# A change to a kernel

A Trainium2 kernel in raw Bass. Each change is traced through the code before it is run; then its result is given, and at the end why.

## The inputs

From the reference program:

~~~python
D_MODEL = 1024
BATCH = 1
SEQ = 128
DEPTH = 1
DEC_BATCH = 1
DEC_SEQ = 512
PAST_LEN = 128
GRID_W = 64
D_RNN = 1024
RNN_HEADS = 16
RNN_HB = D_RNN // RNN_HEADS
CONV_W = 4
RG_C = 8.0
D_POOL = 512
POOL_WINDOWS = (2, 4, 8, 16)
POOL_GROUPS = 4
POOL_GW = D_POOL // POOL_GROUPS
D_IN = 2 * D_RNN + D_POOL + 2 * D_MODEL
PEER_HEADS = 8
PEER_DKEY = 256
PEER_DHALF = PEER_DKEY // 2
N_KEYS = 128
N_EXPERTS = N_KEYS * N_KEYS
PEER_TOPK = 16
PEER_BLOCK = 128
EPS = 1e-6
POS_BASE = 10000.0
kernel_name = 'hybrid_rglru_pool_peer_flow_step'
_drawn_inputs = setup_inputs
def setup_inputs(seed: int = 0) -> dict:
    key = jax.random.key(seed)
    ks = jax.random.split(key, 32)
    f32 = jnp.float32
    def nrm(k, shape, scale):
        return jax.random.normal(k, shape, f32) * scale
    a8 = jax.random.uniform(ks[14], (DEPTH, 2, D_RNN), f32, 0.9, 0.999)
    sig = a8 ** (1.0 / RG_C)
    rg_lambda = jnp.log(sig) - jnp.log1p(-sig)
    return {
        'x_prompt': nrm(ks[0], (BATCH, SEQ, D_MODEL), 1.0),
        'x_sample': nrm(ks[1], (DEC_BATCH, DEC_SEQ, D_MODEL), 1.0),
        'state_rglru': nrm(ks[2], (DEC_BATCH, DEPTH, 2, D_RNN), 0.5),
        'c': nrm(ks[3], (DEC_BATCH, D_MODEL), 1.0),
        'c_ctx': nrm(ks[4], (D_MODEL,), 1.0),
        'norm1_g': 1.0 + nrm(ks[5], (DEPTH, D_MODEL), 0.02),
        'norm2_g': 1.0 + nrm(ks[6], (DEPTH, D_MODEL), 0.02),
        'w_mod': nrm(ks[7], (DEPTH, D_MODEL, 6 * D_MODEL), D_MODEL ** -0.5),
        'b_mod': nrm(ks[8], (DEPTH, 6 * D_MODEL), 0.01),
        'w_in': nrm(ks[9], (DEPTH, D_MODEL, D_IN), D_MODEL ** -0.5),
        'conv_w': nrm(ks[10], (DEPTH, CONV_W, D_RNN), CONV_W ** -0.5),
        'conv_b': nrm(ks[11], (DEPTH, D_RNN), 0.01),
        'rg_wa': nrm(ks[12], (DEPTH, 2, RNN_HEADS, RNN_HB, RNN_HB), RNN_HB ** -0.5),
        'rg_ba': nrm(ks[13], (DEPTH, 2, D_RNN), 0.01),
        'rg_wx': nrm(ks[15], (DEPTH, 2, RNN_HEADS, RNN_HB, RNN_HB), RNN_HB ** -0.5),
        'rg_bx': nrm(ks[16], (DEPTH, 2, D_RNN), 0.01),
        'rg_lambda': rg_lambda,
        'w_up_rnn': nrm(ks[17], (DEPTH, D_RNN, D_MODEL), D_RNN ** -0.5),
        'pool_w': nrm(ks[18], (DEPTH, POOL_GROUPS, POOL_GW, POOL_GW), POOL_GW ** -0.5),
        'pool_b': nrm(ks[19], (DEPTH, D_POOL), 0.01),
        'pool_scale': 1.0 + nrm(ks[20], (DEPTH, D_POOL), 0.02),
        'w_up_pool': nrm(ks[21], (DEPTH, D_POOL, D_MODEL), D_POOL ** -0.5),
        'w_o': nrm(ks[22], (DEPTH, D_MODEL, D_MODEL), D_MODEL ** -0.5),
        'peer_wq': nrm(ks[23], (DEPTH, D_MODEL, PEER_HEADS * PEER_DKEY), D_MODEL ** -0.5),
        'peer_keys': nrm(ks[24], (DEPTH, PEER_HEADS, 2, N_KEYS, PEER_DHALF), PEER_DHALF ** -0.5),
        'peer_u': nrm(ks[25], (DEPTH, N_EXPERTS, D_MODEL), D_MODEL ** -0.5),
        'peer_v': nrm(ks[26], (DEPTH, N_EXPERTS, D_MODEL), 1.0),
        'final_g': 1.0 + nrm(ks[27], (D_MODEL,), 0.02),
    }
def setup_inputs(seed=0):
    import zlib
    import numpy as np
    out = dict(_drawn_inputs(seed))
    spreads = {}
    factors = {'rg_ba': 32.162,
     'rg_bx': 16.334,
     'pool_b': 4.361,
     'pool_scale': 3.482,
     'final_g': 29.426,
     'conv_b': 2.73}
    for name, (base, spread) in spreads.items():
        noise = np.random.default_rng([zlib.crc32(name.encode()), seed]).standard_normal(out[name].shape)
        drawn = base * np.exp(spread * noise) if base else spread * noise
        out[name] = __import__('jax').numpy.asarray(drawn.astype(out[name].dtype))
    for name, factor in factors.items():
        out[name] = (out[name] * factor).astype(out[name].dtype)
    return out
~~~

## The kernel

This version passes the check below. Parts that the changes do not touch are left out, as marked.

~~~python
import concourse.bass as bass
from concourse import mybir
D = 1024
KC = D // 128
TA, TB = 128, 512
T = TA + TB
HALF = T // 2
NT = T // 128
HEADS, TOPK, NKEY = 8, 16, 128
SLOTS = HEADS * TOPK
EPS = 1e-6
RAW, SPL, SBANKS = 4, 2, 2
GAP = 3
W = TA + GAP + TB + 1
WH = W // 2
PADX = 16
PW = PADX + TA + PADX + TB + PADX
BIG = -3.0e38
UR, VR = 8, 4
KS = 32
TD = TB - KS
# ... lines 22 to 28 stand in the diff
    0, 8, 16, 64, 96, 104, 120, 136, 152, 156, 160, 168, 184)
NB = 112
NE = 128
B_U, B_V = NB, NB + NE
def products():
    out = [("xp", 0), ("yr", 0), ("xp", 1), ("yr", 1), ("xp", 2), ("gb", 0), ("xp", 3), ("gb", 1), ("xr", 0), ("xr", 1)]
    for m in range(KC):
        out += beside(m)
    out += [("ga", m) for m in range(2, 6)]
    for m in range(KC):
        out.append(("upr", m))
        if m + 6 < KC:
            out.append(("ga", m + 6))
    return out + [("wo", m) for m in range(KC)] + [("wq", m) for m in range(16)]
def beside(m):
    if m == 0:
        return [("xr", 2), ("ga", 0), ("ga", 1), ("upp", 0)]
    if m < 6:
        return [("xr", m + 2), ("yr", m + 1), ("gb", m + 1), ("upp", m)]
    return [("yr", 7), ("gb", 7)] if m == 6 else [("upp", 6), ("upp", 7)]
def after(name, m):
    if name == "ga":
        return [14 + m] if m >= 2 else []
    if name == "upr":
        return [22 + m]
    if name == "wo":
        return [30 + 2 * m, 31 + 2 * m] if m < 2 else [32 + m]
    return []
def stream():
    out = [("mod", m) for m in range(RAW)]
    for name, m in products():
        out.append((name, m))
        out += [("mod", n) for n in after(name, m)]
        if (name, m) == ("wq", 1):
            out += [("mod", 40 + n) for n in range(8)]
    return out
G = {p: n for n, p in enumerate(products())}
POS = {p: n for n, p in enumerate(stream())}
def dram_block(name, m):
    if name == "mod":
# ... lines 69 to 82 left out
class Chain:
# ... lines 84 to 96 left out
    def wait(self):
        if isinstance(self.base, int):
# ... lines 99 to 104 left out
def build(nc, xT, posT, cT, vecs_d, iota_d, invc_d, gw_d, pw_d, keys_d, wblk, ublk, u_tab, v_tab, ident_d, iota128_d, gel_d, gate_d, yT, st_out):
# ... lines 106 to 121 left out
    rowsX = sb("rowsX", [128, UR - VR, D])
# ... lines 123 to 132 left out
    vecs = sb("vecs", [128, V_END])
# ... lines 134 to 194 left out
    i16 = sb("i16", [128, 3, 2, SLOTS], u32)
# ... lines 196 to 198 left out
    i1b = sb("i1b", [128, 2, SLOTS // 2], bf16)
    ab = sb("ab", [128, 2, SLOTS // 2], u32)
    abf = sb("abf", [128, 2, SLOTS // 2])
    CI = sb("CI", [128, 3, SLOTS], u32)
    oh = sb("oh", [128, 2, SLOTS // 2 * TOPK], bf16)
# ... lines 204 to 206 left out
    keysel = sb("keysel", [128, 2, NT * SLOTS])
    SC = sb("SC", [128, NT * SLOTS])
    SC2 = sb("SC2", [128, NG - SLOTS])
    htok = sb("htok", [128, D])
    htok2 = sb("htok2", [128, D])
    gel = sb("gel", [128, 2, TD])
    den = sb("den", [128, NT * HEADS])
    E = sb("E", [128, NG], u32)
    Eg = sb("Eg", [128, 2, 12], u32)
    actv = sb("actv", [128, NG])
    wgt = sb("wgt", [128, NG])
    rows = sb("rows", [128, VR, D])
# ... lines 219 to 223 left out
    acc, acc2 = htok, htok2
# ... lines 225 to 229 left out
    def row(n):
        return rows[:, n, :] if n < VR else rowsX[:, n - VR, :]
    names = ("x_ld x_pk x_up c_ld pos_ld small_ld keys_ld x_sv x_re tb_ready x_ready ones_ready csig_ready c_ready sq_done sq_used ms_ready std_ready norm_t "
             "hF_ready hi_ready lo_ready prod_done xpp_ready pooled_ready poolmm_done py_ready sp_e sp_ready "
             "conv_done gates_done sig_done gates_act dir_done a_ready merged_ready score_done S_ready "
             "head_done scm_ready exp_ready tr_done htok_ready e_ready row_free act_ready gel_ready acc_ready "
# ... lines 236 to 247 left out
    row_ld = [sem(f"row_ld{j}") for j in range(UR)]
    block = nc.Block().__enter__()
    crow = gygb[0:2, :, :].rearrange("p k t -> p (k t)")[:, 0:16 * 128]
    def col(j):
        return vecs[:, j:j + 1]
    def vcol(j, n=1):
        return vecs[:, ds(j, n)]
# ... lines 255 to 273 left out
    def _(sp_):
        sp_.dma_start(cvec[:, :], cT).then_inc(s["c_ld"], 16)
        sp_.dma_start(vecs[:, :], vecs_d).then_inc(s["c_ld"], 16)
# ... lines 277 to 305 left out
        with sp_.Fori(0, NE // RAW) as i:
# ... lines 307 to 310 left out
        def value_block(i, j):
            sp_.wait_ge(raw_used[j], i + B_V // RAW - 1)
            sp_.dma_start(raw[:, j, :], v_tab[ds(i * (RAW * 128) + j * 128, 128), :]).then_inc(raw_ld[j], 16)
# ... lines 314 to 316 left out
        def gate_rows(i, half, n):
            sp_.dma_start(gates4[half][:, :, :, :].rearrange("p c n t -> p c (n t)"),
                          gate_out[0:6, :, ds(i * 8 + n, 4), :].rearrange("c p n t -> p c (n t)")).then_inc(gt_ld[half], 16)
        sp_.wait_ge(s["row_free"], NG + UR)
# ... lines 321 to 337 left out
        def eight_blocks(i):
            for half in range(2):
                sp_.wait_ge(s["wf_ready"], i * 8 + (half * 4 - 4))
                gate_rows(i, half, 4 * half)
                for j in range(RAW):
                    value_block(i * 2 + half, j)
                    sp_.wait_ge(s["wf_ready"], i * 8 + (half * 4 + j - 3))
                    gate_block(i * 2 + half, j)
        with sp_.Fori(1, NE // 16) as i:
            eight_blocks(i)
        sp_.wait_ge(s["x_pk"], 16)
        sp_.dma_start(x2[:, :, :], x_park).then_inc(s["x_up"], 16)
        with sp_.Fori(NE // 16, NE // 8) as i:
            eight_blocks(i)
        sp_.wait_ge(s["st_ready"], 1)
        sp_.dma_start(st_out, stfin[:, :, :]).then_inc(s["st_st"], 16)
        sp_.wait_ge(s["y_ready"], KC)
        sp_.dma_start(yT, hs[:, :, :]).then_inc(s["y_st"], 16)
        sp_.wait_ge(s["st_st"], 16)
        sp_.wait_ge(s["y_st"], 16)
    @block.gpsimd
    def _(pool):
        def high_of(name, m):
            g, n = G[name, m], POS[name, m]
            pool.wait_ge(raw_ld[n % RAW], n // RAW * 16 + 16)
            pool.tensor_copy(wHi[:, g % 2, :], raw[:, n % RAW, :]).then_inc(s["hi_first"], 1)
        def low_of(name, m):
            g, r, kk = G[name, m], POS[name, m] % RAW, 512 if name == "upp" else D
            if g < 2:
                pool.wait_ge(s["hi_first"], g + 1)
            else:
                pool.wait_ge(s["w_hi"], g + 1)
            pool.tensor_tensor(wLo[:, g % 2, 0:kk], raw[:, r, 0:kk], wHi[:, g % 2, 0:kk].bitcast(f32),
                               ALU.subtract).then_inc(raw_used[r], 1)
        def low(i, per, n):
            pool.wait_ge(s["w_hi"], i * per + (P_U + n + 1))
            pool.tensor_tensor(wLo[:, n % 2, :], raw[:, n % 4, :], wHi[:, n % 2, :].bitcast(f32),
                               ALU.subtract).then_inc(raw_used[n % 4], 1)
        for name, m in products():
            if G[name, m] < 2:
                high_of(name, m)
            low_of(name, m)
        def indices(i, per, col, buf, at, n, count, last=True):
            pool.tensor_copy(Eg[:, buf, at:at + n], E[:, ds(col, n)]).then_inc(s["eg_ready"], 1)
            if last:
                hold(pool, s["eg_ready"], i * per + count, s["pool_held"])
        def gather(i, per, free, n, buf, at, tab):
            hold(pool, s["row_free"], i * per + free, s["pool_held"])
# ... lines 386 to 416 stand in the diff
                    if g % 4 == 3:
                        gather(i, 20, NG + UR - VR + v + 2, (v + 1) % VR, half, 8 + g // 4, v_tab)
    @block.tensor
    def _(pe):
        def cols(t2, k, h):
            return t2[:, k, h * HALF:(h + 1) * HALF]
        def product(name, m, hi, lo, kk=KC, settled=None):
            g = G[name, m]
            used(pe, name, m)
            if g >= 2:
                pe.wait_ge(psum_free[g % 2], g // 2)
            for k in range(kk):
                st = (k == 0)
                if settled is not None:
                    pe.wait_ge(s["lo_ready"], settled + k + 1)
                for a, (w_, xs) in enumerate(((wHi, (hi, lo)), (wLo, (hi,)))):
                    for b, x_ in enumerate(xs):
                        for h in range(2):
                            last = nc.tensor.matmul(P[g % 2][:, h, 0:HALF], w_[:, g % 2, k * 128:(k + 1) * 128],
                                                    cols(x_, k, h), start=(st and a == 0 and b == 0),
                                                    stop=(k == kk - 1 and a == 1))
            last.then_inc(s["prod_done"], 1)
        def norm_sum(n):
            pe.wait_ge(s["sq_used"], (n + 1) * KC)
            for h in range(2):
                last = nc.tensor.matmul(P[2][:, h, 0:HALF], ones[:, :], rstd[:, h * HALF:(h + 1) * HALF],
                                        start=True, stop=True)
            last.then_inc(s["sum_done"], 1)
        def modulation(m):
            n = POS["mod", m]
            pe.wait_ge(raw_ld[n % RAW], n // RAW * 16 + 16)
            for k in range(KC):
                last = nc.tensor.matmul(P[3][:, MODB(m), MODC + m * 2:MODC + m * 2 + 2], raw[:, n % RAW, k * 128:(k + 1) * 128],
                                        cvec[:, 2 * k:2 * k + 2], start=(k == 0), stop=(k == KC - 1))
            last.then_inc(raw_used[n % RAW], 1)
        def pool_matmul(m):
            pe.wait_ge(s["pooled_ready"], m + 1)
            if m > 0:
                pe.wait_ge(s["py_ready"], m)
            for h in range(2):
                last = nc.tensor.matmul(P[2][:, h, 0:HALF], poolw[:, m, :], pooled[:, h * HALF:(h + 1) * HALF],
                                        start=True, stop=True)
            last.then_inc(s["poolmm_done"], 1)
        def modulation_rows(r):
            if r < 2:
# ... lines 462 to 479 left out
        for half in range(2):
            pe.wait_ge(s["crow_ready"], half + 1)
            for m in range(8 * half, 8 * half + 8):
# ... lines 483 to 559 left out
                c0, c1 = ((0, TA), (TA, C0))[n]
                last = nc.tensor.transpose(P[2 + n][0:c1 - c0, k // 4, (k % 4) * 128:(k % 4 + 1) * 128],
                                           hs[:, k, c0:c1], ident[:, :])
            last.then_inc(s["tr_done"], 1)
        product("wq", 0, hHi, hLo, settled=S_H2)
        token_rows(0)
        for i in range(4):
            for j in range(4):
                if i * 4 + j < 15:
                    product("wq", i * 4 + j + 1, hHi, hLo)
                if i * 4 + j == 0:
                    token_rows(1)
                scores(i, j)
        pe.wait_ge(psum_free[0], N_PAIR)
        def expert_scores(i, n0, j):
            pe.wait_ge(raw_used[j], i + (B_U + n0) // 4)
            pe.wait_ge(s["gel_free"], i * 4 + (n0 + j + 1))
            for k in range(KC):
                for a, (w_, xs) in enumerate(((wHi, (hHi, hLo)), (wLo, (hHi,)))):
                    for b, x_ in enumerate(xs):
                        last = nc.tensor.matmul(P[0][:, j % 2, 0:TD], w_[:, j % 2, k * 128:(k + 1) * 128],
                                                x_[:, k, C0:T], start=(k == 0 and a == 0 and b == 0),
                                                stop=(k == KC - 1 and a == 1))
            last.then_inc(s["prod_done"], 1)
        with pe.Fori(0, U1 // 4 - 1) as i:
            for j in range(4):
                expert_scores(i, 0, j)
        pe.wait_ge(s["sm_ready"], 1)
        for t in range(4):
            for dst, src in ((P[1][:, 0, :], keysel[:, 0, :]), (P[1][:, 1, :], keysel[:, 1, :]), (P[3][:, 0, :], SC)):
                last = nc.tensor.transpose(dst[:, t * 128:(t + 1) * 128], src[:, (t + 1) * 128:(t + 2) * 128],
                                           ident[:, :])
        last.then_inc(s["tr2_done"], 1)
        for j in range(4):
            expert_scores(U1 // 4 - 1, 0, j)
        def gates_of(i, j):
            for q in range(2):
                pe.wait_ge(s["oh_ready"], i * 8 + (j * 2 + q + 1))
                pe.wait_ge(s["bank_free"], i * 8 + (j * 2 + q + 1))
                for n in range(4):
# ... lines 600 to 609 stand in the diff
            for k in ((4, 5, 6, 7, 2, 3, 0, 1) if first else range(KC)):
                if first and k == 2:
                    pe.wait_ge(s["bank_free"], 2 + 2 * U2)
                if first and k == 0:
                    pe.wait_ge(s["gel_free"], 2 + NE)
                for a, (w_, xs) in enumerate(((wHi, (wfHi, wfLo)), (wLo, (wfHi,)))):
                    for b, x_ in enumerate(xs):
                        last = nc.tensor.matmul(P[k // 2][:, k % 2, 0:TD], w_[:, j % 2, k * 128:(k + 1) * 128],
                                                x_[j % 2][:, :], start=(first and a == 0 and b == 0),
                                                stop=(final and a == 1))
            last.then_inc(s["prod_done"], 1)
        for j in range(4):
            values(0, j, first=(j == 0))
        with pe.Fori(1, NE // 4 - 1) as i:
            for j in range(4):
                values(i, j)
        for j in range(4):
            values(NE // 4 - 1, j, final=(j == 3))
        pe.wait_ge(s["acc_ready"], 1)
        pe.wait_ge(s["x3_ready"], 1)
        for k in range(KC):
            last = nc.tensor.transpose(P[0][:, k // 4, (k % 4) * 128:(k % 4 + 1) * 128],
                                       acc[:, k * 128:(k + 1) * 128], ident[:, :])
        pe.wait_ge(s["same_ready"], 1)
        for k in range(KC):
            last = nc.tensor.matmul(P[1][:, 0, k * KS:(k + 1) * KS], acc2[:, k * 128:(k + 1) * 128], same[:, :],
                                    start=True, stop=True)
        last.then_inc(s["accT_done"], 1)
        norm_sum(2)
    @block.scalar
    def _(act):
        def actf(out, in_, f, **kw):
            return nc.scalar.activation(out, in_, f, **kw)
        def squares(n):
            for k in range(KC):
                c = n * KC + k
                if n == 1:
                    split(G["wo", k] + 2)
                    evicted(act, "wo", k)
                if c >= 2:
# ... lines 650 to 662 left out
        def his(n0, n, dst, src, ready, r0):
            with act.Fori(0, n) as k:
                act.wait_ge(ready, k + (r0 + 1))
                actf(dst[:, ds(k, 1), :], src[:, ds(k, 1), :], ACT.Copy).then_inc(s["hi_ready"], 1)
        def normed(n, scl, sh0):
            act.wait_ge(s["ms_ready"], n + 1)
            actf(rstd[:, :], rstd[:, :], ACT.Sqrt).then_inc(s["std_ready"], 1)
            if scl is None:
                return
            act.wait_ge(s["mod_ready"], n + 1)
            with act.Fori(0, KC) as k:
# ... lines 674 to 825 left out
        def token_rows(n):
            act.wait_ge(s["tr_done"], n + 1)
            if n == 0:
                last = actf(htok[:, :].rearrange("p (h n) -> p h n", h=2), P[2][:, :, :], ACT.Copy)
            else:
                for g in range(128 // KS):
                    last = actf(htok2[g * KS:(g + 1) * KS, :].rearrange("p (h n) -> p h n", h=2), P[3][0:KS, :, :], ACT.Copy)
            last.then_inc(s["htok_ready"], 1)
        q_out(0)
        token_rows(0)
        for j in range(16):
            if j < 15:
                q_out(j + 1)
            if j == 0:
                token_rows(1)
            s_out(j)
        def gelu_out(i, n0, j):
            h = j % 2
            jj = (j + 2) % 4
            w_hi(i * 4 + (P_U + n0 + j + 2), jj, i + ((B_U + n0 + j + 2) // 4), h)
            act.wait_ge(s["prod_done"], i * 4 + (P_U + n0 + j + 1))
            if not (isinstance(i, int) and i * 4 + n0 + j < 2):
                act.wait_ge(gel_st[h], i * 32 + (n0 + j) // 2 * 16)
            actf(gel[:, h, :], P[0][:, h, 0:TD], ACT.Gelu_apprx_tanh).then_inc(s["gel_free"], 1)
            act.wait_ge(s["gel_free"], i * 4 + (n0 + j + 3))
            act.dma_start(gel_d[ds(i * 4 + (n0 + j), 1), :, 0:TD].rearrange("a p n -> (a p) n"), gel[:, h, :]
                          ).then_inc(gel_st[h], 16)
        for j in range(4):
            gelu_out(0, 0, j)
        with act.Fori(1, U1 // 4 - 2) as i:
            for j in range(4):
                gelu_out(i, 0, j)
        act.wait_ge(s["scm_ready"], 1)
        actf(SC[:, :], SCm, ACT.Exp).then_inc(s["exp_ready"], 1)
        for j in range(8):
            gelu_out(U1 // 4 - 2 + j // 4, 0, j % 4)
        def value_halves(i, j):
            if not (isinstance(i, int) and j < 2):
                w_hi(i * 4 + (P_V + j), j, i + B_V // 4, j % 2)
            act.wait_ge(s["wf_ready"], i * 4 + (j + 1))
# ... lines 866 to 878 stand in the diff
                act.sem_inc(s["act_held"], 1)
            with act.Fori(0, 2) as i:
                for j in range(4):
                    gate_block(i + (t * 4 + half * 2), j, half, i * 32 + j * 8)
            act.wait_ge(s["bank_free"], t * 32 + (half * 16 + 18))
            act.dma_start(gate_in[ds(t * 2 + half, 1), :, :].rearrange("a p m -> (a p) m"),
                          stage[:, half, :, :].rearrange("p n t -> p (n t)")).then_inc(gate_st[half], 16)
        gates_out(0, 0)
        gates_out(0, 1)
        with act.Fori(1, 3) as t:
            gates_out(t, 0)
            gates_out(t, 1)
        for half in range(2):
            act.wait_ge(gate_st[half], 3 * 16)
            for b in range(KEPT // 8):
                n = 3 * 16 + half * (KEPT // 8) + b
                gate_block(n // 4, n % 4, half, b * 8)
        act.wait_ge(s["act_ready"], 1)
        actf(wgt[:, :], actv[:, :], ACT.Gelu_apprx_tanh).then_inc(s["gel_ready"], 1)
        for j in range(1, 4):
            value_halves(0, j)
        with act.Fori(1, NE // 4) as i:
            for j in range(4):
                value_halves(i, j)
        act.wait_ge(s["x3_ready"], 2)
        squares(2)
        normed(2, None, 0)
    @block.vector
    def _(dve):
        V = nc.vector
        ch = Chain(dve, s["dve_c"], s["dve_held"])
        def los(n0, n, dst, hi, src):
            with dve.Fori(0, n) as k:
                dve.wait_ge(s["hi_ready"], k + (n0 + 1))
                V.tensor_tensor(dst[:, ds(k, 1), :], src[:, ds(k, 1), :], hi[:, ds(k, 1), :].bitcast(f32),
                                ALU.subtract).then_inc(s["lo_ready"], 1)
        def mods(m0, cnt):
            if m0:
                used(dve, "mod", m0 + cnt - 1)
            else:
                dve.wait_ge(s["crow_tr"], 1)
            for g in range(2):
                ch.link(V.tensor_tensor(mod[:, m0:m0 + cnt, g], P[3][:, MODB(m0), MODC + 2 * m0 + g:MODC + 2 * (m0 + cnt):2],
                                        vecs[:, V_BMOD + m0:V_BMOD + m0 + cnt], ALU.add))
            ch.wait()
        def scale(dst, m_sc, vg, ready):
            for g in range(2):
                last = V.scalar_tensor_tensor(out=dst[:, :, g], in0=mod[:, m_sc:m_sc + KC, g], scalar=1.0,
                                              in1=vecs[:, vg:vg + KC], op0=ALU.add, op1=ALU.mult)
# ... lines 928 to 942 left out
        def normed(n):
            with dve.Fori(0, KC) as k:
# ... lines 945 to 955 left out
        lam = vecs[:, V_LAM:V_LAM + 16]
# ... lines 957 to 975 left out
        V.tensor_tensor(pbias[:, :], vecs[:, V_PB:V_PB + 4], vecs[:, V_PS:V_PS + 4], ALU.mult)
# ... lines 977 to 980 left out
        for half in range(2):
            dve.wait_ge(s["crow_mm"], 4 * half + 4)
            V.tensor_copy(crow[:, half * 1024:(half + 1) * 1024].rearrange("p (b n) -> p b n", b=2), P[half][0:2, :, :]
# ... lines 984 to 1035 left out
        def direction(m, d):
# ... lines 1037 to 1046 left out
            for g, (c0, c1) in enumerate(((0, TA), (TA + GAP, TA + GAP + TB))):
                init = 0.0 if g == 0 else vecs[:, V_ST + d * 8 + m:V_ST + d * 8 + m + 1]
# ... lines 1049 to 1125 left out
        def place(h, t, k0):
            c = t * SLOTS + h * TOPK + k0
            return SC[:, c:c + 8]
        def search(n, now, before):
            if now is not None:
# ... lines 1131 to 1134 left out
            if before is not None:
                hb, tb_ = before
                cx = CI[:, tb_ % 3, hb * TOPK:(hb + 1) * TOPK]
                last = V.max(place(hb, tb_, 0), cand[:, :])
            ch.step(last)
            if now is not None:
# ... lines 1141 to 1144 left out
            if before is not None:
                V.max_index(cx[:, 0:8], place(hb, tb_, 0), cand[:, :])
                last = V.match_replace(cand2[:, :], place(hb, tb_, 0), cand[:, :], BIG)
            ch.step(last)
            if now is not None:
                for p in range(2):
                    last = V.max(v[:, p, 8:16], sw[:, p, :])
            if before is not None:
                last = V.max(place(hb, tb_, 8), cand2[:, :])
            ch.step(last)
            if now is not None:
                for p in range(2):
                    last = V.max_index(ix[:, p, 8:16], v[:, p, 8:16], sw[:, p, :])
            if before is not None:
                last = V.max_index(cx[:, 8:16], place(hb, tb_, 8), cand2[:, :])
            if now is not None:
# ... lines 1161 to 1166 left out
        def dots(i, per, n, vec):
            dve.wait_ge(row_ld[n % UR], i * (per // UR * 16) + (n // UR * 16 + 16))
            V.scalar_tensor_tensor(out=row(n % UR), in0=row(n % UR), scalar=1.0, in1=vec[:, :],
                                   op0=ALU.mult, op1=ALU.mult, accum_out=actv[:, ds(i * per + n, 1)]
                                   ).then_inc(s["row_free"], 1)
        dotted = [0, 0]
        def early_dots(n):
            for _ in range(min(n, dotted[1] - dotted[0])):
                dots(0, 0, dotted[0], htok)
                dotted[0] += 1
        def select(t, h0, h1):
            n = (h1 - h0) * TOPK
            c, abn, abfn, ohn = CI[:, t % 3, h0 * TOPK:h1 * TOPK], ab[:, :, 0:n], abf[:, :, 0:n], oh[:, :, 0:n * TOPK]
            ch.link(V.tensor_copy(i1b[:, :, 0:n], i16[:, t % 3, :, h0 * TOPK:h1 * TOPK]))
            ch.link(V.tensor_copy(abfn[:, 0, :], c))
            ch.step(V.tensor_scalar(abn[:, 0, :], c, 3, None, ALU.bitwise_and))
            ch.step(V.tensor_copy(abfn[:, 1, :], abn[:, 0, :]))
            ch.step(V.tensor_tensor(abfn[:, 1, :], abfn[:, 0, :], abfn[:, 1, :], ALU.subtract))
            early_dots(1)
            ch.step(V.tensor_scalar(abfn[:, 1, :], abfn[:, 1, :], 3.0, -192.0, ALU.mult, ALU.add))
            ch.step(V.scalar_tensor_tensor(out=abfn[:, 1, :], in0=abfn[:, 0, :], scalar=64.0, in1=abfn[:, 1, :],
                                           op0=ALU.is_ge, op1=ALU.mult))
            ch.step(V.tensor_tensor(abn[:, 1, :], abfn[:, 0, :], abfn[:, 1, :], ALU.add))
            early_dots(1)
            V.tensor_scalar(abn[:, 0, :], abn[:, 1, :], 4, None, ALU.logical_shift_right)
            ch.step(V.tensor_scalar(abn[:, 1, :], abn[:, 1, :], 15, None, ALU.bitwise_and))
            ch.step(V.tensor_copy(abfn, abn))
            o3 = ohn.rearrange("p a (k b) -> p a k b", b=TOPK)
            ch.step(V.tensor_tensor(o3, abfn.unsqueeze(3).broadcast_to([128, 2, n, TOPK]),
                                    iota16[:, :].unsqueeze(1).unsqueeze(1).broadcast_to([128, 2, n, TOPK]), ALU.is_equal))
            early_dots(1)
            for p in range(2):
                o4 = ohn[:, p, :].rearrange("p (h k b) -> p h k b", k=TOPK, b=TOPK)
                i4 = i1b[:, p, 0:n].rearrange("p (h b) -> p h b", b=TOPK).unsqueeze(2).broadcast_to(
                    [128, h1 - h0, TOPK, TOPK])
                ins = V.tensor_tensor(o4, o4, i4, ALU.mult)
            ch.step(ins)
            early_dots(1)
            for p in range(2):
                ins = V.tensor_reduce(keysel4[:, p, t, h0 * TOPK:h1 * TOPK], ohn[:, p, :].rearrange("p (c b) -> p c b", b=TOPK),
                                      AX.X, ALU.add)
            ins.then_inc(s["head_done"], 1)
            early_dots(1)
        def row_numbers(t, selects):
            dve.wait_ge(s["head_done"], selects)
            if t == 0:
                last = V.scalar_tensor_tensor(out=E[:, 0:SLOTS], in0=keysel[:, 0, 0:SLOTS], scalar=float(NKEY),
                                              in1=keysel[:, 1, 0:SLOTS], op0=ALU.mult, op1=ALU.add)
            else:
                for g in range(128 // KS):
                    c = SLOTS + g * KS
                    last = V.scalar_tensor_tensor(out=E[g * KS:(g + 1) * KS, SLOTS:NG], in0=keysel[0:KS, 0, c:c + KS],
                                                  scalar=float(NKEY), in1=keysel[0:KS, 1, c:c + KS], op0=ALU.mult, op1=ALU.add)
            last.then_inc(s["e_ready"], 1)
        units = [(h, t) for h in range(6) for t in range(3)] + [(6, 0), (6, 1), (7, 0), (6, 2), (7, 1), (7, 2)]
        units += [(h, t) for t in range(3, NT) for h in range(HEADS)]
        before, heads, selects = None, 0, 0
        for n, unit in enumerate(units + [None]):
            if unit is not None and unit[0] >= heads:
                heads = unit[0] + 1
                dve.wait_ge(s["S_ready"], 2 * heads)
            search(n, unit, before)
# ... lines 1229 to 1243 stand in the diff
        dve.wait_ge(s["head_done"], selects)
        sc3 = SC[:, :].rearrange("p (g k) -> p g k", k=TOPK)
        scm3 = SCm.rearrange("p (g k) -> p g k", k=TOPK)
        V.tensor_tensor(scm3, sc3, sc3[:, :, 0:1].broadcast_to([128, NT * HEADS, TOPK]), ALU.subtract
                        ).then_inc(s["scm_ready"], 1)
        dve.wait_ge(s["exp_ready"], 1)
        ch.step(V.tensor_reduce(den[:, :], sc3, AX.X, ALU.add))
# ... lines 1251 to 1257 stand in the diff
        ch.step(last)
        dve.wait_ge(s["tr2_done"], 1)
        V.tensor_copy(keysel[:, :, TA:T], P[1][:, :, :])
        ch.step(V.tensor_copy(SC[:, TA:T], P[3][:, 0, :]))
        def low(i, per, prod, n):
# ... lines 1263 to 1269 stand in the diff
                    c = i * 96 + (C0 + b * 8 + q * 4)
                    V.tensor_tensor(ohB[:, q, :, :], iota128[:, :].unsqueeze(1).broadcast_to([128, 4, 128]),
                                    keysel[:, 1:2, ds(c, 4)].rearrange("p a n -> p (a n)").unsqueeze(2).broadcast_to(
                                        [128, 4, 128]), ALU.is_equal)
                    for n in range(4):
                        last = V.tensor_scalar(ohA[:, q, n, :], iota128[:, :],
# ... lines 1276 to 1284 stand in the diff
        early_dots(4)
        low(0, 0, P_U + U1, 0)
# ... lines 1287 to 1296 stand in the diff
        def start_sums():
            V.memset(accB[:, :], 0.0)
            V.memset(acc2[:, :], 0.0)
            ch.link(V.memset(acc[:, :], 0.0))
        def row_weights():
            dve.wait_ge(s["gel_ready"], 1)
            V.tensor_tensor(wgt[:, SLOTS:NG], wgt[:, SLOTS:NG], SC2[:, :], ALU.mult)
            ch.step(V.tensor_tensor(wgt[:, 0:SLOTS], wgt[:, 0:SLOTS], SC[:, 0:SLOTS], ALU.mult))
        def weigh(i, n, into, weight):
            dve.wait_ge(row_ld[n % VR], i * (20 // VR * 16) + (NG // UR * 16 + n // VR * 16 + 16))
            dve.wait_ge(s["row_free"], i * 20 + (NG + UR + n - 1))
            V.scalar_tensor_tensor(out=into[:, :], in0=rows[:, n % VR, :], scalar=weight, in1=into[:, :],
                                   op0=ALU.mult, op1=ALU.add).then_inc(s["row_free"], 1)
        def weighs(i, c):
            weigh(i, c + c // 4, acc if c % 2 == 0 else accB, wgt[:, ds(i * 16 + c, 1)])
            if c % 4 == 3:
                weigh(i, c + c // 4 + 1, acc2, wgt[:, ds(i * 4 + (SLOTS + c // 4), 1)])
        def expert_weights(i):
            for j in range(16):
                half = j // 4 % 2
                if j % 4 == 0:
                    dve.wait_ge(gt_ld[half], i * 32 + (j // 8 * 16 + 16))
                dve.wait_ge(gs_ld[j % 4], i * 64 + (j // 4 * 16 + 16))
                if isinstance(i, int) and j == 1:
                    dve.wait_ge(s["prod_done"], P_V)
                V.tensor_tensor(wf[j % 2][:, 0:384].rearrange("p (c t) -> p c t", c=6), gates4[half][:, :, j % 4, :],
                                gsr[:, j % 4, 0:384].rearrange("p (c t) -> p c t", c=6), ALU.mult)
                V.tensor_tensor(wf[j % 2][:, 384:TD].rearrange("p (c t) -> p c t", c=2),
                                stage[:, :, ds(i * 16 + j, 1), 0:KEPT].rearrange("p c a t -> p c (a t)"),
                                gsr[:, j % 4, 384:TD].rearrange("p (c t) -> p c t", c=2), ALU.mult
                                ).then_inc(s["wf_ready"], 1)
                if not (isinstance(i, int) and j < 3):
                    weighs(i, j - 3)
                low(i, 16, P_V, j)
                dve.wait_ge(s["whi_ready"], i * 16 + (j + 1))
                V.tensor_tensor(wfLo[j % 2][:, :], wf[j % 2][:, :], wfHi[j % 2][:, :].bitcast(f32), ALU.subtract
                                ).then_inc(s["wlo_ready"], 1)
                if isinstance(i, int) and j == 0:
                    start_sums()
                if isinstance(i, int) and j == 2:
                    row_weights()
        expert_weights(0)
        with dve.Fori(1, NE // 16) as i:
# ... lines 1340 to 1342 left out
        dve.wait_ge(s["row_free"], 2 * NG + UR)
# ... lines 1344 to 1360 left out
        with dve.Fori(0, KC) as k:
            V.scalar_tensor_tensor(out=hs[:, ds(k, 1), :].rearrange("p a n -> p (a n)"),
                                   in0=x2[:, ds(k, 1), :].rearrange("p a n -> p (a n)"),
                                   scalar=vecs[:, ds(k + V_FG, 1)], in1=rstd[:, :],
                                   op0=ALU.mult, op1=ALU.mult).then_inc(s["y_ready"], 1)
    block.__exit__(None, None, None)
def layout(inputs):
# ... lines 1368 to 1386 left out
    vecs = np.concatenate([feat(a["norm1_g"][0], 8), feat(a["norm2_g"][0], 8), feat(a["b_mod"][0], 48),
# ... lines 1388 to 1415 left out
    out = dict(xT=xT, posT=posT, cT=cT, vecs=vecs, iota=iota, invc=invc, gw=gw, pw=pw, keysT=keysT, wblk=w_all, ublk=ub,
               u_tab=a["peer_u"][0], v_tab=a["peer_v"][0], ident=np.eye(128, dtype=np.float32),
# ... lines 1418 to 1436 left out
~~~

## The check

Each version is built for the chip and then run in the instruction-level simulator with its race detector on. The run must end, and the outputs must be finite and agree with the reference within bounds. A version can fail by a data race, a semaphore race, a deadlock, NaN or inf, wrong values, a read of memory that it has not written, or a refusal by the build. The simulator fills memory that was never written with NaN and refuses most reads of bytes that still belong to an earlier tile.

## Change 1, to the kernel above

~~~diff
--- before.py
+++ after.py
@@ -22,7 +22,7 @@
 C0 = TA + KS
 U1, U2 = 68, 60
 NG = SLOTS + KS * SLOTS // 128
-D1 = 96
+D1 = 88
 KEPT = 48
 PAIRS = 112
 V_N1, V_N2, V_BMOD, V_CW, V_CB, V_BA, V_BX, V_LAM, V_PB, V_PS, V_FG, V_ST, V_END = (
@@ -386,31 +386,27 @@
             pool.indirect_dma_start(out=row(n), out_offset=None, in_=tab,
                                     in_offset=bass.IndirectOffsetOnAxis(ap=Eg[:, buf, at:at + 1], axis=0)
                                     ).then_inc(row_ld[n], 16)
-        with pool.Fori(0, 1) as i:
-            for j in range(4):
-                low(i, 4, j)
+        for b in range(8):
+            low(0, 0, b)
         pool.wait_ge(s["x_pk"], 16)
         pool.wait_ge(s["e_ready"], 1)
         pool.wait_ge(s["row_free"], UR)
-        with pool.Fori(0, D1 // 24) as i:
-            for b in range(16):
-                low(i, 16, 4 + b)
-                for g in range(b * 3 // 2, (b + 1) * 3 // 2):
-                    if g % 12 == 0:
-                        indices(i, 2, i * 24 + g, g // 12, 0, 12, g // 12 + 1)
-                    gather(i, 24, g + 1, g % UR, g // 12, g % 12, u_tab)
-        for part in range(2):
-            pool.wait_ge(s["e_ready"], part + 1)
-            with pool.Fori(0, 2) as i:
-                for g in range(16):
-                    seq = D1 + 32 * part + g
-                    if g % 8 == 0:
-                        indices(i, 2, i * 16 + seq, g // 8, 0, 8, D1 // 12 + part * 4 + g // 8 + 1)
-                    gather(i, 16, seq + 1, g % UR, g // 8, g % 8, u_tab)
+        for b in range(U1 - 8):
+            low(0, 0, 8 + b)
+            for g in range(b * D1 // (U1 - 8), (b + 1) * D1 // (U1 - 8)):
+                if g % 8 == 0:
+                    indices(0, 0, g, g // 8 % 2, 0, 8, g // 8 + 1)
+                gather(0, 0, g + 1, g % UR, g // 8 % 2, g % 8, u_tab)
+        pool.wait_ge(s["e_ready"], 2)
+        with pool.Fori(0, (NG - D1) // 24) as i:
+            for g in range(24):
+                if g % 12 == 0:
+                    indices(i, 2, i * 24 + (D1 + g), (D1 // 8 + g // 12) % 2, 0, 12, D1 // 8 + g // 12 + 1)
+                gather(i, 24, D1 + g + 1, (D1 + g) % UR, (D1 // 8 + g // 12) % 2, g % 12, u_tab)
         with pool.Fori(0, NE // 16) as i:
             for half in range(2):
                 indices(i, 4, i * 16 + half * 8, half, 0, 8, 0, last=False)
-                indices(i, 4, i * 4 + (SLOTS + half * 2), half, 8, 2, D1 // 12 + 8 + half * 2 + 2)
+                indices(i, 4, i * 4 + (SLOTS + half * 2), half, 8, 2, D1 // 8 + (NG - D1) // 12 + half * 2 + 2)
                 for g in range(8):
                     v = half * 10 + g + g // 4
                     gather(i, 20, NG + UR - VR + v + 1, v % VR, half, g, v_tab)
@@ -600,10 +596,15 @@
                     last = nc.tensor.matmul(P[1][:, q, n * 128:(n + 1) * 128], ohB[:, q, n, :], ohA[:, q, n, :],
                                             start=True, stop=True)
                 last.then_inc(s["gmm_done"], 1)
-        with pe.Fori(0, U2 // 4) as i:
+        with pe.Fori(0, U2 // 4 - 1) as i:
             for j in range(4):
+                expert_scores(i, U1, j)
                 gates_of(i, j)
-                expert_scores(i, U1, j)
+        for j in range(3):
+            expert_scores(U2 // 4 - 1, U1, j)
+            gates_of(U2 // 4 - 1, j)
+        gates_of(U2 // 4 - 1, 3)
+        expert_scores(U2 // 4 - 1, U1, 3)
         def values(i, j, first=False, final=False):
             pe.wait_ge(raw_used[j], i + B_V // 4)
             pe.wait_ge(s["wlo_ready"], i * 4 + (j + 1))
@@ -866,13 +867,16 @@
             act.wait_ge(s["prod_done"], i * 4 + (P_V + j - 1))
             actf(wfHi[j % 2][:, :], wf[j % 2][:, :], ACT.Copy).then_inc(s["whi_ready"], 1)
         def gate_block(ib, j, half, off):
+            last = isinstance(ib, int) and ib * 4 + j == U2 - 1
+            if not last:
+                gelu_out(ib, U1, j)
             for q in range(2):
                 act.wait_ge(s["gmm_done"], ib * 8 + (j * 2 + q + 1))
                 dst = stage[:, half, :, ds(off + q * 4, 4)].rearrange("p n t -> p t n")
                 actf(dst, P[1][:, q, :].rearrange("p (t n) -> p t n", t=4), ACT.Copy).then_inc(s["bank_free"], 1)
-            if isinstance(ib, int) and ib * 4 + j == U2 - 1:
+            if last:
                 value_halves(0, 0)
-            gelu_out(ib, U1, j)
+                gelu_out(ib, U1, j)
         def gates_out(t, half):
             if not isinstance(t, int):
                 act.wait_ge(gate_st[half], t * 16)
@@ -1229,15 +1233,16 @@
             early_dots(2)
             if before is not None:
                 hb, tb_ = before
-                starts = {3: 0, 6: 4, 7: 7} if tb_ == 0 else {3: 0, 7: 4}
-                if hb in starts:
-                    select(tb_, starts[hb], hb + 1)
+                parts = {3: [(0, 4)], 6: [(4, 7)], 7: [(7, 8)]} if tb_ == 0 else {7: [(0, 4), (4, 8)]} if tb_ < 3 else {
+                    3: [(0, 4)], 7: [(4, 8)]}
+                for h0, h1 in parts.get(hb, ()):
+                    select(tb_, h0, h1)
                     selects += 1
                 if hb == HEADS - 1 and tb_ < 2:
                     row_numbers(tb_, selects)
                     if tb_ == 0:
                         dve.sem_inc(s["row_free"], UR)
-                        dotted[1] = 90
+                        dotted[1] = D1 - 18
                 elif n < len(units):
                     early_dots(1)
             before = unit
@@ -1251,7 +1256,8 @@
         ch.step(V.reciprocal(den[:, :], den[:, :]))
         V.tensor_tensor(sc3, sc3, den[:, :].unsqueeze(2).broadcast_to([128, NT * HEADS, TOPK]), ALU.mult
                         ).then_inc(s["sm_ready"], 1)
-        early_dots(90)
+        dotted[1] = D1 - 6
+        early_dots(D1 - 6)
         dve.wait_ge(s["sm_ready"], 1)
         for g in range(128 // KS):
             last = V.tensor_copy(SC2[g * KS:(g + 1) * KS, :], SC[0:KS, SLOTS + g * KS:SLOTS + (g + 1) * KS])
@@ -1263,7 +1269,7 @@
             dve.wait_ge(s["w_hi"], i * per + (prod + n + 1))
             V.tensor_tensor(wLo[:, n % 2, :], raw[:, n % 4, :], wHi[:, n % 2, :].bitcast(f32), ALU.subtract
                             ).then_inc(raw_used[n % 4], 1)
-        def one_hots(i, vec, final=False):
+        def one_hots(i, first, vecs, final=False):
             for b in range(12):
                 for q in range(2):
                     dve.wait_ge(s["bank_free"], i * 24 + (b * 2 + q + 1))
@@ -1276,9 +1282,9 @@
                                                keysel[:, 0:1, ds(c + n, 1)].rearrange("p a n -> p (a n)"),
                                                SC[:, ds(c + n, 1)], ALU.is_equal, ALU.mult)
                     last.then_inc(s["oh_ready"], 1)
-                if vec is not None:
-                    for g in range(b * 4 // 3, (b + 1) * 4 // 3):
-                        dots(i, 16, D1 + g, vec)
+                for g in range(b * 4 // 3, (b + 1) * 4 // 3):
+                    if g < len(vecs):
+                        dots(i, 16, first + g, vecs[g])
                 if not (final and b >= 10):
                     low(i, 12, P_U + U1, b + 2)
         dotted[1] = D1
@@ -1287,10 +1293,10 @@
         early_dots(2)
         low(0, 0, P_U + U1, 1)
         with dve.Fori(0, 2) as i:
-            one_hots(i, htok)
-        with dve.Fori(2, 4) as i:
-            one_hots(i, htok2)
-        one_hots(4, None, final=True)
+            one_hots(i, D1, [htok] * 16)
+        one_hots(2, D1, [htok] * 8 + [htok2] * 8)
+        one_hots(3, D1, [htok2] * 16)
+        one_hots(4, D1, [htok2] * 8, final=True)
         dve.wait_ge(s["row_free"], NG + UR)
         dve.sem_inc(s["act_ready"], 1)
         dve.wait_ge(s["bank_free"], 2 + 2 * U2)
~~~

### Trace

1. The hunks, in order.
 - `D1` goes 96 to 88.
 - Pool: 8 lows, then 60 lows interleaved with 88 gathers in index groups of 8. One `e_ready` 2 wait follows, then `Fori(0, 3)` of 24 gathers in groups of 12. The `eg_ready` count in the value loop changes. Touched: `Eg`, `E`, rows, `row_ld`, `row_free`, `eg_ready`, `raw_used`.
 - PE: `expert_scores` moves before `gates_of`, except for block 59. Touched: `P[0]`, `P[1]`, `prod_done`, `gmm_done`.
 - ScalarE: `gelu_out` moves before the gate copies, except for the last block.
 - VectorE: select parts are regrouped. `dotted[1]` becomes 70, then 82, then 88. `one_hots` takes a list of dot vectors.

2. Constants: NG = 128 + 32 = 160, UR = 8, VR = 4, U1 = 68, U2 = 60. Lows: 8 + 60 = 68 = U1. Gathers: 88 + 3·24 = 160 = NG. `eg_ready` groups: 11 + 6 = 17. The value loop expects 11 + 6 + 2 = 19 after its first two copies, and 17 + 2 = 19. Counts agree.

3. Do the dots match the gathers? `one_hots` does 16 dots per trip: i=0,1 cover 88..119 with `htok`. i=2 covers 120..127 with `htok` and 128..135 with `htok2`. i=3 covers 136..151, and i=4 covers 152..159, at b = 0..5. The switch at 128 = SLOTS is right. Row slot `(D1 + g) % UR` starts at 88 % 8 = 0 and 24 is a multiple of 8. `dots` waits on `row_ld` 88//8·16+16 = 192, the twelfth load of slot 0. Correct.

4. Can the early dots deadlock? ScalarE stops at `scm_ready` after gelu 59, having made high parts to block 61, so Pool can pass low 61 (b = 53). At b = 53 the gathers are 77 and 78. VectorE needs only dots 0..69 before `scm_ready`, so gathers to 69 suffice. Gather 78 needs `row_free` 79, that is 71 dots, and stalls there; lows to 61 are out, so scores 0..59 finish. After `sm_ready`, dots to 81 need b = 55 (gathers 80, 81), low 63, and a high part from gelu 61; scores 60 and 61 wait on nothing from VectorE beyond those dots. Dots 82..85 reach b = 58, low 66, whose high part needs gelu 64; the PE runs score 64 after the transposes, already released. Dots 86 and 87 reach b = 59, low 67. No cycle.

5. Does the PE/ScalarE reorder close a cycle? For block k the PE does score k, then gates k. Score k needs VectorE low k, issued after `one_hots` k-2. ScalarE does gelu k on `prod_done`, producing high part k+2, then copies gates k. VectorE one-hots k+1 need `bank_free` (k+1)·2+q+1, met by the copies of block k if two increments are preset, as `2 + 2 * U2` suggests. Nothing waits on itself. At block 59 both engines take gates first and score last, and `value_halves(0, 0)` waits only for `prod_done` P_V-1, met by score 58. Orders agree.

6. Do the select parts lose data? For t = 1, 2 both halves run after head 7; `CI` and `i16` slots are t % 3 and t = 3 starts after t = 0 is selected. In t = 1 two selects run in a row, but `oh` is rewritten only after several `ch.step`s. `row_numbers` waits for `head_done` at `selects`. It closes.

7. Is `Eg` reused safely? Pool issues gather n once `row_free` >= n+1, which counts 8 preset plus dots, so dots 0..n-8 are done and their row DMAs have landed. Before the copy at sequence number m, the last gather issued is m-1, so gathers through m-9 are known complete.
 - Static, g = 16: buffer 0, old users 0..7, known through 7. Exact.
 - g = 80: buffer 0, old users 64..71, known through 71. Exact.
 - First loop trip, m = 88: buffer (11+0)%2 = 1, old users 72..79, known through 79. Exact.
 - m = 100: buffer 0, old users 80..87, known through 91. Fine.
 - m = 112: buffer 1, old users 88..99, known through 103. Fine.
 - Last, m = 148: buffer (11+1)%2 = 0, old users 124..135, known through 139. Fine.

8. What about the handover to the value loop? Its first lines are `indices(i, 4, i * 16 + half * 8, half, 0, 8, 0, last=False)` with half = 0: a `tensor_copy` into `Eg[:, 0, 0:8]`, then one into `Eg[:, 0, 8:10]`. The group just before it, gathers 148..159, also sits in buffer 0, at columns 0..11. Before the change the last group had `g // 8` = 1, buffer 1, so buffer 0 was one group older. After the change the buffer does not alternate here.

9. Does any wait close that? After gather 159 the known completions run through 151, that is columns 0..3. Gathers 152..157 use columns 4..9, and the copies write those columns. `indices` waits only after its copy, on `eg_ready`. No `row_free` or `row_ld` wait stands between gather 159 and the copy; the next `hold` on `row_free` comes later, in the first value `gather`.

10. Does Pool program order close it? The Trainium skill's GPSIMD page says that consecutive Pool instructions are no barrier between Q7 cores, and its DMA page says that the completion semaphore is the ordering an author has. A pair of Q7 cores generates the descriptors, while each of the eight cores copies its own 16 partitions. So the copies into columns 4..9 have nothing ordering them after the offset reads of gathers 152..157. The distances in step 7 show that the schedule before the value loop keeps every `Eg` rewrite behind landed gathers.

11. Are the value gathers' rows otherwise safe? v = 0 waits for `row_free` 165, dots through 156, and the last dot on row slot 0 is 152. Safe.

12. Forecast: counts, dots, deadlock candidates and operand legality hold. The fault met is an unordered write of `Eg[:, 0, 4:10]` against the offset reads of gathers 152..157, a data race present on every schedule. The remaining doubt is whether the detector treats the offset read as part of the DMA or as done at issue.

Verdict before the run: it fails with a data race (chance of passing: 17 in 100).

### Result

The version failed with a data race.

~~~text
RaceCondition: Single-core race (core 0)
WRITE(Eg) without proper synchronization with prior op READ(Eg) that updates row_ld0 to 320, but this WRITE only waited on row_ld0 >= 304.
Prior Instruction I-1653 :  PL DMACopy out=[dt.float32@rows_set:[[4096, 128], [1, 1024]]] in=[dt.float32@in_u_tab_set:[[1024, 16384], [1, 1024]], dt.uint32@Eg_set+4:[[24, 128], [1, 1]], R[Pool_last_index_1651]] queue=qPoolDynamic mode=Copy oob_is_err=True cce_op=AluOpType.bypass single_packet=False ant_dge_precooked=False  update:S[row_ld0]+=16
Current Instruction I-1710 :  PL TensorCopy out=[dt.uint32@Eg_set:[[24, 128], [1, 8]]] in=[dt.uint32@E_set:R[Pool_tmp_1715][[160, 128], [1, 8]]]  update:S[eg_ready]++1
~~~

## Trying a fix

Steps 8 and 9 found this: the read of Eg+4 is gather 152, twentieth load of slot 0, hence row_ld0 320. The write is the value loop's first index copy; its ordering reaches only gather 144's 304. Taking buffer 1 first restores alternation without an added wait.

~~~diff
--- before.py
+++ after.py
@@ -406,11 +406,11 @@
         with pool.Fori(0, NE // 16) as i:
             for half in range(2):
-                indices(i, 4, i * 16 + half * 8, half, 0, 8, 0, last=False)
-                indices(i, 4, i * 4 + (SLOTS + half * 2), half, 8, 2, D1 // 8 + (NG - D1) // 12 + half * 2 + 2)
+                indices(i, 4, i * 16 + half * 8, 1 - half, 0, 8, 0, last=False)
+                indices(i, 4, i * 4 + (SLOTS + half * 2), 1 - half, 8, 2, D1 // 8 + (NG - D1) // 12 + half * 2 + 2)
                 for g in range(8):
                     v = half * 10 + g + g // 4
-                    gather(i, 20, NG + UR - VR + v + 1, v % VR, half, g, v_tab)
+                    gather(i, 20, NG + UR - VR + v + 1, v % VR, 1 - half, g, v_tab)
                     if g % 4 == 3:
-                        gather(i, 20, NG + UR - VR + v + 2, (v + 1) % VR, half, 8 + g // 4, v_tab)
+                        gather(i, 20, NG + UR - VR + v + 2, (v + 1) % VR, 1 - half, 8 + g // 4, v_tab)
     @block.tensor
     def _(pe):
~~~

The first value copies now overwrite buffer 1, last read by gathers 136 to 147, while completions through 151 are known. Buffer 0 is rewritten after value gather 9, whose row_free 174 covers all 160 dots. Later trips still alternate, and every eg_ready count stays. The copies and gathers swap together. What remains is a second fault in the reordered gates, scores or selects that this race hid. Chance of passing: 80 in 100.

The patched version passed the check.

The run confirms the cure in the simulator; the patched version was not run on a chip. It adds no wait and keeps `D1` at 88, the regrouped gathers and both reorders, so no part of the change or overlap is given up. The two `indices` calls and both gathers form one hunk and need each other. No other printed `Eg` rewrite before the value loop needs mending: step 7's distances hold.

## Why change 1 failed

The first value copies overwrote offsets of gathers 152 to 157 with no wait that covers those gathers, directly or through `row_free`. The message names gather 152: `row_ld0` had to reach 320, and the ordering reached only 304. The Trainium skill's GPSIMD page agrees that Pool program order does not hold one core's copy behind another core's work on an earlier instruction. By that page a chip could gather wrong rows; not run.

Before the change the last groups were 144..151 in buffer 0 and 152..159 in buffer 1, so the first value copy overwrote entries known to have landed.

The trace in hindsight. The forecast of a data race was right, and steps 8 and 9 decided it.

One side remark in step 5 is false: `value_halves(0, 0)` does not wait only for `prod_done`, since it first waits for `wf_ready` 1. VectorE raises that after the last gate copies, and the printed lines show no wait on score 59 before it, so step 5's conclusion stands. Some of the loads it waits for are issued in left-out lines; the patched run ended, so there is no deadlock there.

Step 5 rests partly on a guess, "if two increments are preset". Step 4 uses high parts whose helper `w_hi` is left out. Step 12's doubt is settled: the checker counts the offset read as part of the DMA until its completion is waited for. The patched version keeps the reordered engines and regrouped selects, so the simulator accepts those.

To carry over. When a change alters the group size or count that feeds a two-buffer index scheme, check the parity at the handover to the next loop. Compare the entries its first copy overwrites with the last gather that the issued waits prove landed.
